# A change to a kernel

A Trainium2 kernel in Tile. Each change is traced through the code before it is run; then its result is given, and at the end why.

## The inputs

From the reference program:

~~~python
D_MODEL = 1024
BATCH = 1
SEQ = 256
DEPTH = 2
CTX_LEN = 256
GRID_W = 64
D_FF = 2816
N_MOD = 9
EPS = 1e-6
D_MIX = 1024
F_GROUPS = 4
F_GROUP_DIM = 64
F_W = F_GROUPS * F_GROUP_DIM
CONV_HEADS = 4
CONV_HEAD_DIM = 64
CONV_W = CONV_HEADS * CONV_HEAD_DIM
CONV_K = 3
MLA_HEADS = 8
QK_NOPE = 64
QK_ROPE = 32
V_DIM = 64
Q_LORA = 384
KV_LORA = 256
MLA_OUT = MLA_HEADS * V_DIM
ROPE_BASE = 10000.0
AXIS_ROPE = QK_ROPE // 2
Q_BLOCK = 128
ATTN_SCALE = (QK_NOPE + QK_ROPE) ** -0.5
OFF_F = 0
OFF_CB = OFF_F + F_W
OFF_CC = OFF_CB + CONV_W
OFF_CX = OFF_CC + CONV_W
OFF_Q = OFF_CX + CONV_W
OFF_KV = OFF_Q + Q_LORA
OFF_KR = OFF_KV + KV_LORA
IN_COLS = OFF_KR + QK_ROPE
kernel_name = "hybrid_fourier_conv_mla_macaron_dit"
_drawn_inputs = setup_inputs
def setup_inputs(seed: int = 0) -> dict:
    key = jax.random.key(seed)
    ks = jax.random.split(key, 24)
    L, D = DEPTH, D_MODEL
    def nrm(k, shape, scale):
        return jax.random.normal(k, shape, jnp.float32) * scale
    def gain(k, shape):
        return 1.0 + 0.02 * jax.random.normal(k, shape, jnp.float32)
    return {
        "x": nrm(ks[0], (BATCH, SEQ, D), 1.0),
        "c": nrm(ks[1], (BATCH, D), 1.0),
        "ctx": nrm(ks[2], (BATCH, CTX_LEN, D), 1.0),
        "c_ctx": nrm(ks[3], (D,), 1.0),
        "w_mod": nrm(ks[4], (L, D, N_MOD * D), 0.5 * D ** -0.5),
        "b_mod": nrm(ks[5], (L, N_MOD * D), 0.02),
        "ffn1_norm": gain(ks[6], (L, D)),
        "ffn1_w_in": nrm(ks[7], (L, D, 2 * D_FF), D ** -0.5),
        "ffn1_w_out": nrm(ks[8], (L, D_FF, D), D_FF ** -0.5),
        "mix_norm": gain(ks[9], (L, D)),
        "w_in": nrm(ks[10], (L, D, IN_COLS), D ** -0.5),
        "conv_w": nrm(ks[11], (L, CONV_K, CONV_W), CONV_K ** -0.5),
        "q_norm": gain(ks[12], (L, Q_LORA)),
        "w_uq": nrm(ks[13], (L, Q_LORA, MLA_HEADS * (QK_NOPE + QK_ROPE)), Q_LORA ** -0.5),
        "kv_norm": gain(ks[14], (L, KV_LORA)),
        "w_ukv": nrm(ks[15], (L, KV_LORA, MLA_HEADS * (QK_NOPE + V_DIM)), KV_LORA ** -0.5),
        "w_out": nrm(ks[16], (L, D_MIX, D), D_MIX ** -0.5),
        "ffn2_norm": gain(ks[17], (L, D)),
        "ffn2_w_in": nrm(ks[18], (L, D, 2 * D_FF), D ** -0.5),
        "ffn2_w_out": nrm(ks[19], (L, D_FF, D), D_FF ** -0.5),
        "final_norm": gain(ks[20], (D,)),
    }
def setup_inputs(seed=0):
    import zlib
    import numpy as np
    out = dict(_drawn_inputs(seed))
    spreads = {}
    factors = {'ctx': 3.698,
     'ffn1_norm': 8.0,
     'mix_norm': 5.768,
     'q_norm': 41.082,
     'kv_norm': 48.456,
     'ffn2_norm': 45.338,
     'final_norm': 8.786}
    for name, (base, spread) in spreads.items():
        noise = np.random.default_rng([zlib.crc32(name.encode()), seed]).standard_normal(out[name].shape)
        drawn = base * np.exp(spread * noise) if base else spread * noise
        out[name] = __import__('jax').numpy.asarray(drawn.astype(out[name].dtype))
    for name, factor in factors.items():
        out[name] = (out[name] * factor).astype(out[name].dtype)
    return out
~~~

## The kernel

This version passes the check below.

~~~python
from contextlib import ExitStack
import numpy as np
import concourse.bass as bass
import concourse.tile as tile
from concourse import mybir
F32 = mybir.dt.float32
F32R = mybir.dt.float32r
I32 = mybir.dt.int32
AF = mybir.ActivationFunctionType
ALU = mybir.AluOpType
AX = mybir.AxisListType
PSUM = bass.MemoryType.PSUM
P = 128
D = 1024
NT = 256
DEPTH = 2
D_FF = 2816
NJ = D_FF // P
KD = D // P
HEADS = 8
NOPE, ROPE, VD = 64, 32, 64
Q_LORA, KV_LORA = 384, 256
KQ, KKV = Q_LORA // P, KV_LORA // P
GRID_W = 64
EPS = 1e-6
SCALE = (NOPE + ROPE) ** -0.5
THIRDS = ((0, 8), (8, 15), (15, 22))
NSV = 107
SV_B, SV_F1, SV_MX, SV_F2, SV_Q, SV_KV, SV_CONV = 0, 72, 80, 88, 96, 99, 101
HALVES = ((0, 256), (256, 512))
R2 = 60
STG = 3
NST = 2
def emit(ctx, tc, io):
    nc = tc.nc
    pe, dve, act, pool, sp = nc.tensor, nc.vector, nc.scalar, nc.gpsimd, nc.sync
    cpool = ctx.enter_context(tc.tile_pool(name="cpool", bufs=1))
    sbp = ctx.enter_context(tc.tile_pool(name="sbp", bufs=1))
    psp = ctx.enter_context(tc.tile_pool(name="psp", bufs=1, space=PSUM))
    cnt = [0]
    def nm(s):
        cnt[0] += 1
        return f"{s}{cnt[0]}"
    def r2(dt=F32R, w=512):
        return sbp.tile([P, w], dt, tag="r2", bufs=R2, name=nm("r"))
    def r1():
        return sbp.tile([P, 256], F32, tag="r1", bufs=8, name=nm("h"))
    def hl(n):
        if n <= 256:
            t = r2()
            return t[:, :256], t[:, 256:512]
        return r2(), r2()
    def small(shape, dt=F32):
        return sbp.tile(shape, dt, tag="sm", bufs=32, name=nm("s"), padded_shape=[P, 2])
    def mmps():
        return psp.tile([P, 512], F32, tag="mm", bufs=6, name=nm("p"))
    def auxps():
        return psp.tile([P, 512], F32, tag="aux", bufs=1, name=nm("x"))
    X = [cpool.tile([P, 512], F32, name=f"X{k}", tag=f"X{k}") for k in range(KD)]
    sv = cpool.tile([P, DEPTH, NSV], F32, name="sv")
    fng = cpool.tile([P, KD], F32, name="fng")
    cT = cpool.tile([P, KD, 2], F32, name="cT")
    ident = cpool.tile([P, P], F32, name="ident")
    m4 = cpool.tile([P, P], F32, name="m4")
    qmask = cpool.tile([P, 2], F32, name="qmask")
    ones = cpool.tile([P, 1], F32, name="ones")
    sp.dma_start(out=cT, in_=io["cT"])
    sp.dma_start(out=sv, in_=io["sv"])
    sp.dma_start(out=ident, in_=io["ident"])
    for k in range(KD):
        sp.dma_start(out=X[k], in_=io["xT"][:, k])
    sp.dma_start(out=m4, in_=io["m4"])
    sp.dma_start(out=qmask, in_=io["qmask"])
    sp.dma_start(out=fng, in_=io["fng"])
    dve.memset(ones, 1.0)
    sc = cpool.tile([P, KD, 32], F32, name="sc")
    dve.memset(sc, 0.0)
    act.activation(sc[:, :, 0:2], cT, AF.Silu)
    modc = [cpool.tile([P, 2, 72], F32, name=f"modc{l}", tag=f"modc{l}") for l in range(DEPTH)]
    Gs = [[cpool.tile([P, 2, KD], F32, name=f"G{l}{i}", tag=f"G{l}{i}") for i in range(3)] for l in range(DEPTH)]
    hg = [[cpool.tile([P, 2, KD], F32, name=f"hg{l}{i}", tag=f"hg{l}{i}") for i in range(3)] for l in range(DEPTH)]
    def load(src, w):
        t = sbp.tile([P, 2048], F32, tag="raw", bufs=3, name=nm("w"))
        sp.dma_start(out=t[:, :w], in_=src)
        return t
    def split(raw, o, w):
        h = sbp.tile([P, 1024], F32R, tag="wh", bufs=4, name=nm("wh"))
        l = sbp.tile([P, 1024], F32R, tag="wl", bufs=4, name=nm("wl"))
        act.copy(h[:, :w], raw[:, o:o + w])
        dve.tensor_tensor(out=l[:, :w], in0=raw[:, o:o + w], in1=h[:, :w].bitcast(F32), op=ALU.subtract)
        return h, l
    def load_split(src, widths):
        raw = load(src, sum(widths))
        out, o = [], 0
        for w in widths:
            out.append(split(raw, o, w))
            o += w
        return out
    def mm3(ps, w, x, start, stop):
        (wh, wl), (xh, xl) = w, x
        pe.matmul(ps, wh, xh, start=start, stop=False)
        pe.matmul(ps, wh, xl, start=False, stop=False)
        pe.matmul(ps, wl, xh, start=False, stop=stop)
    def wsl(u, k, n=P):
        return u[0][:, k * n:(k + 1) * n], u[1][:, k * n:(k + 1) * n]
    def xsl(t, a, b):
        return t[0][:, a:b], t[1][:, a:b]
    def acc_mm(ps, unit, xs, a, b, koff=0, n=P):
        nk = len(xs)
        for k in range(nk):
            mm3(ps, wsl(unit, koff + k, n), xsl(xs[k], a, b), k == 0, k == nk - 1)
    def hl_from(src, h, l):
        act.copy(h, src)
        dve.tensor_tensor(out=l, in0=src, in1=h.bitcast(F32), op=ALU.subtract)
    def mod_cols(l, c0, n, view):
        for v in range(2):
            dve.tensor_tensor(out=modc[l][:, v, c0:c0 + n], in0=view(v),
                              in1=sv[:, l, SV_B + c0:SV_B + c0 + n], op=ALU.add)
    def mod_G(l, i, k0=0, k1=KD):
        for v in range(2):
            c0 = (3 * i + 1) * 8
            g0 = (SV_F1, SV_MX, SV_F2)[i]
            dve.scalar_tensor_tensor(
                out=Gs[l][i][:, v, k0:k1], in0=modc[l][:, v, c0 + k0:c0 + k1], scalar=1.0,
                in1=sv[:, l, g0 + k0:g0 + k1], op0=ALU.add, op1=ALU.mult)
    def mod_gate(l, i):
        dve.tensor_scalar(hg[l][i], modc[l][:, :, (3 * i + 2) * 8:(3 * i + 3) * 8],
                          1.0 if i == 1 else 0.5, None, op0=ALU.mult)
    def mod_group(l, g):
        nch = 4 if g < 4 else 2
        np_ = nch * 32
        ps = psp.tile([P, 512], F32, tag="mod", bufs=1, name=nm("m"))
        for k in range(KD):
            raw = load(io["wmod"][l, g, k] if g < 4 else io["wmod4"][l, k], nch * 512)
            for j in range(nch):
                pe.matmul(ps[32 * j:32 * j + 32, :], sc[:, k], raw[:, j * 512:(j + 1) * 512],
                          start=(k == 0), stop=(k == KD - 1), tile_position=(0, 32 * j))
            if k < KD - 1:
                yield
        row = r2(F32)
        act.copy(row[:np_], ps[:np_])
        pt = auxps()
        for b in range(4):
            pe.transpose(pt[:, b * np_:(b + 1) * np_], row[:np_, b * P:(b + 1) * P], ident[:np_, :np_])
        src = pt[:, :4 * np_].rearrange("p (b j e) -> p j b e", b=4, e=32)
        for v in range(2):
            c0, n = g * 16, 4 * nch
            dve.tensor_tensor(out=modc[l][:, v, c0:c0 + n].rearrange("p (j b) -> p j b", b=4),
                              in0=src[:, :, :, v],
                              in1=sv[:, l, SV_B + c0:SV_B + c0 + n].rearrange("p (j b) -> p j b", b=4),
                              op=ALU.add)
        if g == 0:
            mod_G(l, 0)
        if g == 1:
            mod_gate(l, 0)
        if g == 2:
            mod_G(l, 1)
            mod_gate(l, 1)
        if g == 3:
            mod_G(l, 2)
        if g == 4:
            mod_gate(l, 2)
        yield
    def mod_first(q):
        ps = psp.tile([P, 512], F32, tag="mod", bufs=1, name=nm("m"))
        for hf in range(2):
            raw = load(io["wmod0"][q, hf], 2048)
            for j in range(4):
                pe.matmul(ps[32 * j:32 * j + 32, :], sc[:, hf * 4 + j], raw[:, j * 512:(j + 1) * 512],
                          start=(hf == 0), stop=(hf == 1), tile_position=(0, 32 * j))
        row = r2(F32)
        act.copy(row, ps)
        pt = auxps()
        for b in range(4):
            pe.transpose(pt[:, b * P:(b + 1) * P], row[:, b * P:(b + 1) * P], ident)
        red = sbp.tile([P, 4, 2], F32, tag="red", bufs=2, name=nm("e"))
        dve.tensor_reduce(out=red, in_=pt.rearrange("p (b j e) -> p b e j", b=4, e=32)[:, :, 0:2, :],
                          axis=AX.X, op=ALU.add)
        for w in range(2):
            for v in range(2):
                c0 = w * 8 + 2 * q
                dve.tensor_tensor(out=modc[0][:, v, c0:c0 + 2], in0=red[:, 2 * w:2 * w + 2, v],
                                  in1=sv[:, 0, SV_B + c0:SV_B + c0 + 2], op=ALU.add)
        mod_G(0, 0, 2 * q, 2 * q + 2)
    def mod_stream():
        for l in range(DEPTH):
            for g in range(1 if l == 0 else 0, 5):
                for k, _ in enumerate(mod_group(l, g)):
                    yield l * 5 + g if k == KD - 1 else -1
    mods = mod_stream()
    mod_done = [0]
    def mod_step():
        r = next(mods, None)
        if r is not None and r >= 0:
            mod_done[0] = r
    def mod_until(l, g):
        while mod_done[0] < l * 5 + g:
            mod_step()
    class Stats:
        def __init__(self):
            self.acc = {}
        def add(self, t, s):
            a, b = HALVES[s]
            if s not in self.acc:
                self.acc[s] = r1()
                act.activation(self.acc[s], t[:, a:b], AF.Square)
            else:
                sq = r1()
                act.activation(sq, t[:, a:b], AF.Square)
                dve.tensor_tensor(out=self.acc[s], in0=self.acc[s], in1=sq, op=ALU.add)
        def rb(self, s, n, alloc=auxps):
            acc = self.acc.pop(s)
            ps = alloc()
            for tt in range(2):
                pe.matmul(ps[:, tt:tt + 1], acc[:, tt * P:(tt + 1) * P], ones, start=True, stop=True)
            v = small([P, 2])
            dve.tensor_scalar(v, ps[:, 0:2], 1.0 / n, EPS, op0=ALU.mult, op1=ALU.add)
            ih = small([P, 2], I32)
            dve.tensor_scalar(ih, v.bitcast(I32), 1, None, op0=ALU.logical_shift_right)
            y = small([P, 2])
            dve.tensor_scalar(y.bitcast(I32), ih, -1, 0x5F3759DF, op0=ALU.mult, op1=ALU.add)
            for _ in range(3):
                t1 = small([P, 2])
                dve.scalar_tensor_tensor(out=t1, in0=y, scalar=-0.5, in1=y, op0=ALU.mult, op1=ALU.mult)
                t2 = small([P, 2])
                dve.tensor_tensor(out=t2, in0=t1, in1=v, op=ALU.mult)
                y2 = small([P, 2])
                dve.scalar_tensor_tensor(out=y2, in0=t2, scalar=1.5, in1=y, op0=ALU.add, op1=ALU.mult)
                y = y2
            rb = ps[:, P:P + 256]
            for tt in range(2):
                pe.matmul(rb[:, tt * P:(tt + 1) * P], y[:, tt:tt + 1].to_broadcast([P, P]), ident,
                          start=True, stop=True)
            return rb
    def modulate(st, l, i, s, h):
        a, b = HALVES[s]
        rb = st.rb(s, D)
        for k in range(KD):
            t = r1()
            dve.scalar_tensor_tensor(out=t, in0=X[k][:, a:b], scalar=Gs[l][i][:, s, k:k + 1],
                                     in1=rb, op0=ALU.mult, op1=ALU.mult)
            sh = modc[l][:, s, 3 * i * 8 + k:3 * i * 8 + k + 1]
            act.activation(h[k][0][:, a:b], t, AF.Identity, bias=sh)
            dve.scalar_tensor_tensor(out=h[k][1][:, a:b], in0=t, scalar=sh,
                                     in1=h[k][0][:, a:b].bitcast(F32), op0=ALU.add, op1=ALU.subtract)
    def gain_norm(st, src, goff, l, s, out, n):
        a, b = HALVES[s]
        rb = st.rb(s, n, mmps)
        for k, t0 in enumerate(src):
            t = r1()
            dve.scalar_tensor_tensor(out=t, in0=t0[:, a:b], scalar=sv[:, l, goff + k:goff + k + 1],
                                     in1=rb, op0=ALU.mult, op1=ALU.mult)
            hl_from(t, out[k][0][:, a:b], out[k][1][:, a:b])
    def new_h():
        return [hl(512) for _ in range(KD)]
    def update(ps, pa, m, s, gate, st):
        a, b = HALVES[s]
        dve.scalar_tensor_tensor(out=X[m][:, a:b], in0=ps[:, pa:pa + 256], scalar=gate[:, s, m:m + 1],
                                 in1=X[m][:, a:b], op0=ALU.mult, op1=ALU.add)
        if st is not None:
            st.add(X[m], s)
    def proj_out(unit, xs, gate, st, ss, stagger):
        lead = 8 - stagger if len(ss) == 2 else 8
        w = {}
        for m in range(lead):
            ps = mmps()
            u, ko = unit(m)
            acc_mm(ps[:, :256 * len(ss)], u, xs, 0, 256 * len(ss), ko)
            for s in ss:
                update(ps, 256 * s, m, s, gate, st)
        for m in range(lead, 8):
            w[m] = unit(m)
        for s in ss:
            a, b = HALVES[s]
            for m in range(lead, 8):
                ps = mmps()
                acc_mm(ps[:, :256], w[m][0], xs, a, b, w[m][1])
                update(ps, 0, m, s, gate, st)
    def unit_cache(src, nk, per, step=None):
        got = {}
        def unit(m):
            i = m // per
            if i not in got:
                if step is not None:
                    step()
                us = load_split(src(i // 2), [per * nk * P] * 2)
                got[i // 2 * 2], got[i // 2 * 2 + 1] = us
            return got[i], (m % per) * nk
        return unit
    def ffn(l, i, st, ss, want, stagger, nstag):
        win = io["f1in" if i == 0 else "f2in"]
        wo = io["f1out" if i == 0 else "f2out"]
        n = 256 * len(ss)
        h = new_h() if n == 512 else [hl(256) for _ in range(KD)]
        acts = [None] * NJ
        if len(ss) == 1:
            nstag = 0
        def gu(j, a, b, u):
            pg, pu = mmps(), mmps()
            acc_mm(pg[:, :b - a], u[0], h, a, b)
            acc_mm(pu[:, :b - a], u[1], h, a, b)
            sg, av = r2(F32), r2(F32)
            act.activation(sg[:, :b - a], pg[:, :b - a], AF.Silu)
            dve.tensor_tensor(out=av[:, :b - a], in0=sg[:, :b - a], in1=pu[:, :b - a], op=ALU.mult)
            hl_from(av[:, :b - a], acts[j][0][:, a:b], acts[j][1][:, a:b])
        def out_third(t, last):
            k0, k1 = THIRDS[t]
            if t == 0:
                mod_until(l, 1 if i == 0 else 4)
            unit = unit_cache(lambda mp: wo[t][l, mp], k1 - k0, 1)
            proj_out(unit, [acts[k] for k in range(k0, k1)], hg[l][i], want if last else None, ss,
                     stagger if last else 0)
        for s in ss:
            modulate(st, l, i, s, h)
        us = {}
        for j in range(nstag):
            us[j] = load_split(win[l, j], [1024, 1024])
            acts[j] = hl(n)
        for s in ss:
            for j in range(nstag):
                gu(j, *HALVES[s], us[j])
        done = 0
        for j in range(nstag):
            mod_step()
        for j in range(nstag, NJ):
            u = load_split(win[l, j], [1024, 1024])
            acts[j] = hl(n)
            gu(j, 0, n, u)
            mod_step()
            if done < 2 and j == THIRDS[done][1]:
                out_third(done, False)
                done += 1
        out_third(2, True)
    def mix(l, st, want, stagger):
        last = l == DEPTH - 1
        ss = (0, 1)
        qs = (0,) if last else (0, 1)
        nq = 256 * len(qs)
        h = new_h()
        for s in ss:
            modulate(st, l, 1, s, h)
        wtile_ = unit_cache(lambda i: io["win"][l, i], KD, 1)
        def wtile(t):
            return wtile_(t)[0]
        def wmm(t, n):
            ps = mmps()
            acc_mm(ps[:, :n], wtile(t), h, 0, n)
            return ps
        lat = [r2(F32) for _ in range(KQ + KKV)]
        stq, stkv = Stats(), Stats()
        first = 2
        pss = {}
        for s in ss:
            a, b = HALVES[s]
            for t in range(first):
                pss[t, s] = mmps()
                acc_mm(pss[t, s][:, :256], wtile(t), h, a, b)
                act.copy(lat[t][:, a:b], pss[t, s][:, :256])
                (stkv if t < KKV else stq).add(lat[t], s)
        for t in range(first, KQ + KKV):
            nn = 512 if t < KKV else nq
            ps = wmm(t, nn)
            act.copy(lat[t][:, :nn], ps[:, :nn])
            for s in ss if t < KKV else qs:
                (stkv if t < KKV else stq).add(lat[t], s)
        ta = r2(F32)
        sp.dma_start(out=ta, in_=io["ropek"])
        ps = wmm(5, 512)
        ka = r2(F32)
        dve.tensor_tensor(out=ka, in0=ps, in1=ta, op=ALU.mult)
        hkv = [(r2(), r2()) for _ in range(KKV)]
        for s in ss:
            gain_norm(stkv, lat[:KKV], SV_KV, l, s, hkv, KV_LORA)
        hq = [hl(nq) for _ in range(KQ)]
        for s in qs:
            gain_norm(stq, lat[KKV:], SV_Q, l, s, hq, Q_LORA)
        psk = mmps()
        pe.matmul(psk, m4, ka, start=True, stop=True)
        kset = []
        for _ in range(2):
            e, o = (r2(), r2()), (r2(), r2())
            hl_from(psk[64:128], e[0][64:128], e[1][64:128])
            hl_from(psk[0:64], o[0][0:64], o[1][0:64])
            kset.append((e, o))
        mixed = {}
        fh = []
        for t in (6, 7):
            ps = wmm(t, nq)
            f = hl(nq)
            hl_from(ps[:, :nq], f[0][:, :nq], f[1][:, :nq])
            fh.append(f)
        gcs, uu = [], []
        for t in (8, 9):
            ps = wmm(t, nq)
            g = r2(F32)
            act.copy(g[:, :nq], ps[:, :nq])
            gcs.append(g)
        for t in (10, 11):
            ps = wmm(t, nq)
            u = r2(F32)
            dve.tensor_tensor(out=u[:, :nq], in0=gcs[t - 10][:, :nq], in1=ps[:, :nq], op=ALU.mult)
            uu.append(u)
        for t in (12, 13):
            c = t - 12
            u = uu[c]
            cw = [sv[:, l, SV_CONV + k * 2 + c:SV_CONV + k * 2 + c + 1] for k in range(3)]
            y = r2(F32)
            dve.tensor_scalar(y[:, :nq], u[:, :nq], cw[1], None, op0=ALU.mult)
            for s in qs:
                a, b = HALVES[s]
                dve.scalar_tensor_tensor(out=y[:, a + 1:b], in0=u[:, a:b - 1], scalar=cw[0],
                                         in1=y[:, a + 1:b], op0=ALU.mult, op1=ALU.add)
                dve.scalar_tensor_tensor(out=y[:, a:b - 1], in0=u[:, a + 1:b], scalar=cw[2],
                                         in1=y[:, a:b - 1], op0=ALU.mult, op1=ALU.add)
            ps = wmm(t, nq)
            yv = r2(F32)
            dve.tensor_tensor(out=yv[:, :nq], in0=y[:, :nq], in1=ps[:, :nq], op=ALU.mult)
            cv = hl(nq)
            hl_from(yv[:, :nq], cv[0][:, :nq], cv[1][:, :nq])
            mixed[2 + c] = cv
        d64, csn = load_split(io["dft"], [256, 1024])
        ys = {}
        for s in qs:
            for tt in range(2):
                ps = mmps()
                c0 = s * 256 + tt * P
                for ft in range(2):
                    mm3(ps[:, ft * 256:(ft + 1) * 256], xsl(fh[ft], c0, c0 + P), xsl(d64, 0, 256), True, True)
                y = (r2(), r2())
                hl_from(ps, y[0], y[1])
                ys[s, tt] = y
        for ft in range(2):
            mixed[ft] = hl(nq)
        for s in qs:
            a, b = HALVES[s]
            for ft in range(2):
                ps = mmps()
                for i, (tt, cs) in enumerate(((0, 0), (0, 1), (1, 0), (1, 1))):
                    o = ft * 256 + cs * P
                    c = (tt * 2 + cs) * 256
                    mm3(ps[:, :256], xsl(ys[s, tt], o, o + P), xsl(csn, c, c + 256), i == 0, i == 3)
                hl_from(ps[:, :256], mixed[ft][0][:, a:b], mixed[ft][1][:, a:b])
        proj_out(unit_cache(lambda i: io["wout"][l, 0, i], 4, 2), [mixed[k] for k in range(4)], hg[l][1], None, qs, 0)
        wk, wv = load_split(io["wukv"][l], [1024, 1024])
        vv = []
        for kt in range(4):
            ps = mmps()
            for k in range(KKV):
                mm3(ps, xsl(hkv[k], kt * P, (kt + 1) * P), wsl(wv, k, 512), k == 0, k == KKV - 1)
            v = (r2(), r2())
            hl_from(ps, v[0], v[1])
            vv.append(v)
        tab = r2(F32)
        sp.dma_start(out=tab, in_=io["ropeq"])
        att = []
        for pr in range(HEADS // 2):
            ps = mmps()
            acc_mm(ps, wk, hkv, 0, 512, koff=pr * KKV)
            ke, ko = kset[pr % 2]
            hl_from(ps[0:64], ke[0][0:64], ke[1][0:64])
            hl_from(ps[64:128], ko[0][64:128], ko[1][64:128])
            if pr % 2 == 0:
                wqs = load_split(io["wuq"][l, pr // 2], [2 * KQ * P] * 2)
            wq = wqs[pr % 2]
            m = hl(nq)
            att.append(m)
            for e in range(2):
                kk = (ke, ko)[e]
                ps = mmps()
                acc_mm(ps[:, :nq], wq, hq, 0, nq, koff=e * KQ)
                qf = r2(F32)
                dve.tensor_tensor(out=qf[:, :256], in0=ps[:, :256], in1=tab[:, e * 256:(e + 1) * 256], op=ALU.mult)
                if nq > 256:
                    dve.tensor_scalar(qf[:, 256:], ps[:, 256:], qmask[:, e:e + 1], None, op0=ALU.mult)
                q = hl(nq)
                hl_from(qf[:, :nq], q[0][:, :nq], q[1][:, :nq])
                for s in qs:
                    k0 = 0 if s == 0 else 256
                    nk = 512 - k0
                    nkt = nk // P
                    a, b = HALVES[s]
                    pn = []
                    for qt in range(2):
                        c0 = a + qt * P
                        ps = mmps()
                        mm3(ps[:, :nk], xsl(q, c0, c0 + P), xsl(kk, k0, 512), True, True)
                        mx = small([P, 1])
                        dve.tensor_reduce(out=mx, in_=ps[:, :nk], axis=AX.X, op=ALU.max)
                        nb = small([P, 1])
                        dve.tensor_scalar(nb, mx, -SCALE, None, op0=ALU.mult)
                        ex = r2(F32)
                        sm = small([P, 1])
                        act.activation(ex[:, :nk], ps[:, :nk], AF.Exp, bias=nb, scale=SCALE, accum_out=sm)
                        rs = small([P, 1])
                        dve.reciprocal(out=rs, in_=sm)
                        pool.tensor_scalar(ex[:, :nk], ex[:, :nk], rs, 1.0, op0=ALU.mult, op1=ALU.mult)
                        pn.append(ex)
                    pts = []
                    for bk in range(nkt // 2):
                        pt = mmps()
                        for kt in range(2):
                            for qt in range(2):
                                o = kt * 256 + qt * P
                                pe.transpose(pt[:, o:o + P], pn[qt][:, (bk * 2 + kt) * P:(bk * 2 + kt + 1) * P], ident)
                        t = (r2(), r2())
                        hl_from(pt, t[0], t[1])
                        pts.append(t)
                    po = mmps()
                    for kt in range(nkt):
                        mm3(po[:, :256], xsl(vv[k0 // P + kt], pr * P, (pr + 1) * P),
                            xsl(pts[kt // 2], (kt % 2) * 256, (kt % 2) * 256 + 256), kt == 0, kt == nkt - 1)
                    r0 = e * 64
                    hl_from(po[r0:r0 + 64, :256], m[0][r0:r0 + 64, a:b], m[1][r0:r0 + 64, a:b])
        proj_out(unit_cache(lambda i: io["wout"][l, 1, i], 4, 2), att, hg[l][1], want, qs, stagger)
    st = Stats()
    for k in range(KD):
        for s in range(2):
            st.add(X[k], s)
    for q in range(4):
        mod_first(q)
    for l in range(DEPTH):
        last = l == DEPTH - 1
        st2 = Stats()
        mod_until(l, 0)
        ffn(l, 0, st, (0, 1), st2, STG, 0 if l == 0 else NST)
        st = Stats()
        mod_until(l, 2)
        mix(l, st2, st, STG)
        st2 = Stats()
        mod_until(l, 3)
        ffn(l, 2, st, (0,) if last else (0, 1), st2, STG, NST)
        st = st2
    rb = st.rb(0, D)
    for k in range(KD):
        o = r1()
        dve.scalar_tensor_tensor(out=o, in0=X[k][:, :256], scalar=fng[:, k:k + 1], in1=rb,
                                 op0=ALU.mult, op1=ALU.mult)
        sp.dma_start(out=io["out"][k], in_=o)
def _constants():
    f = np.float32
    ident = np.eye(P, dtype=f)
    r = np.arange(P)
    m4 = ((r[:, None] < 64) & (r[:, None] % 32 == r[None, :] % 32)).astype(f)
    rows = NT // GRID_W
    inv = f(1.0) / (f(10000.0) ** (np.arange(0, 16, 2, dtype=f) / f(16)))
    row = np.repeat(np.arange(rows), GRID_W).astype(f)
    col = np.tile(np.arange(GRID_W), rows).astype(f)
    ang = np.stack([row[:, None] * inv, col[:, None] * inv], axis=1).astype(f)
    cos, sin = np.cos(ang).astype(f), np.sin(ang).astype(f)
    cr, sr = np.zeros((32, NT), f), np.zeros((32, NT), f)
    for a in range(2):
        for hf in range(2):
            for i in range(8):
                cr[a * 16 + hf * 8 + i] = cos[:, a, i]
                sr[a * 16 + hf * 8 + i] = -sin[:, a, i] if hf == 0 else sin[:, a, i]
    o32, z32, o64 = np.ones((32, NT), f), np.zeros((32, NT), f), np.ones((64, NT), f)
    ropek = np.concatenate([np.concatenate([cr, sr, cr, sr]), np.concatenate([o32, z32, o32, z32])], 1)
    ropeq = np.concatenate([np.concatenate([o64, cr, sr]), np.concatenate([cr, sr, o64])], 1)
    e1, e0 = np.ones(32, f), np.zeros(32, f)
    qmask = np.stack([np.concatenate([e1, e1, e1, e0]), np.concatenate([e1, e0, e1, e1])], 1)
    k64 = np.arange(64)
    a64 = 2 * np.pi * ((k64[:, None] * k64[None]) % 64) / 64
    c64, s64 = np.cos(a64), np.sin(a64)
    z = np.zeros((64, 64))
    d64 = np.concatenate([np.block([[c64, z], [z, c64]]), np.block([[s64, z], [z, s64]])], 1)
    t = np.arange(NT)
    an = 2 * np.pi * ((t[:, None] * t[None]) % NT) / NT
    cn, sn = np.cos(an) / 128, -np.sin(an) / 128
    csn = np.stack([cn.reshape(2, P, NT), sn.reshape(2, P, NT)], 2)
    csn = csn.transpose(1, 0, 2, 3).reshape(P, 1024)
    dft = np.concatenate([d64, csn], 1).astype(f)
    return dict(ident=ident, m4=m4, ropek=np.ascontiguousarray(ropek), ropeq=ropeq, qmask=qmask, dft=dft)
def _layout(v):
    c = np.ascontiguousarray
    L = DEPTH
    out = {}
    xt = np.concatenate([v["x"][0], v["ctx"][0]], 0).T
    out["xT"] = c(xt.reshape(KD, P, 512).transpose(1, 0, 2))
    out["cT"] = c(np.stack([v["c"][0], v["c_ctx"]], 1).reshape(KD, P, 2).transpose(1, 0, 2))
    col = lambda a: a.reshape(L, -1, P)
    sv = np.concatenate([col(v["b_mod"]), col(v["ffn1_norm"]), col(v["mix_norm"]), col(v["ffn2_norm"]),
                         col(v["q_norm"]), col(v["kv_norm"]), col(v["conv_w"])], 1)
    out["sv"] = c(sv.transpose(2, 0, 1))
    out["fng"] = c(v["final_norm"].reshape(KD, P).T)
    wm = v["w_mod"].reshape(L, KD, P, 9 * D)
    out["wmod"] = c(wm[..., :8192].reshape(L, KD, P, 4, 2048).transpose(0, 3, 1, 2, 4))
    out["wmod4"] = c(wm[..., 8192:])
    w0 = wm[0][..., :2048].reshape(2, 4, P, 2, 4, 256)
    out["wmod0"] = c(w0.transpose(4, 0, 2, 1, 3, 5).reshape(4, 2, P, 2048))
    for i in (1, 2):
        out[f"f{i}in"] = c(v[f"ffn{i}_w_in"].reshape(L, KD, P, 2, NJ, P).transpose(0, 4, 2, 3, 1, 5)
                           .reshape(L, NJ, P, 2048))
        wo = v[f"ffn{i}_w_out"].reshape(L, NJ, P, 4, 2, P)
        for t, (a, b) in enumerate(THIRDS):
            out[f"f{i}out{t}"] = c(wo[:, a:b].transpose(0, 3, 2, 4, 1, 5).reshape(L, 4, P, 2 * (b - a) * P))
    rot = np.concatenate([np.arange(16 * a + 8 * (1 - h), 16 * a + 8 * (1 - h) + 8) for a in range(2) for h in range(2)])
    kr = 1664 + np.arange(32)
    krt = 1664 + rot
    cols = np.concatenate([1408 + np.arange(256), 1024 + np.arange(384), kr, krt, kr, krt, np.arange(256),
                           512 + np.arange(512), 256 + np.arange(256)])
    win = v["w_in"][:, :, cols].reshape(L, KD, P, 7, 2, P)
    out["win"] = c(win.transpose(0, 3, 2, 4, 1, 5).reshape(L, 7, P, 2048))
    qc = []
    for h in range(HEADS):
        n, r = h * 96 + np.arange(64), h * 96 + 64 + np.arange(32)
        rt = h * 96 + 64 + rot
        qc.append(np.concatenate([n, r, rt] if h % 2 == 0 else [r, rt, n]))
    wq = v["w_uq"][:, :, np.concatenate(qc)].reshape(L, KQ, P, 4, 2, P)
    wq = wq.transpose(0, 3, 2, 4, 1, 5).reshape(L, 2, 2, P, 2 * KQ * P)
    out["wuq"] = c(wq.transpose(0, 1, 3, 2, 4).reshape(L, 2, P, 4 * KQ * P))
    wk = v["w_ukv"].reshape(L, KKV, P, HEADS, 2, 64)
    uk = wk[..., 0, :].reshape(L, KKV, P, 4, P).transpose(0, 2, 3, 1, 4).reshape(L, P, 1024)
    uv = wk[..., 1, :].reshape(L, KKV, P, 512).transpose(0, 2, 1, 3).reshape(L, P, 1024)
    out["wukv"] = c(np.concatenate([uk, uv], 2))
    out["wout"] = c(v["w_out"].reshape(L, 2, 4, P, 2, 4, P).transpose(0, 1, 4, 3, 5, 2, 6).reshape(L, 2, 2, P, 2048))
    return out
def kernel(**inputs):
    import concourse.bacc as _bacc
    from concourse.bass_utils import run_bass_kernel_spmd as _run
    nc = _bacc.Bacc("TRN2", target_bir_lowering=False, num_devices=1)
    arrays = _layout({k: np.asarray(a) for k, a in inputs.items()})
    arrays.update(_constants())
    arrays = {f"in_{k}": a for k, a in arrays.items()}
    io = {k[3:]: nc.dram_tensor(k, a.shape, mybir.dt.from_np(a.dtype), kind="ExternalInput").ap()
          for k, a in arrays.items()}
    for i in (1, 2):
        io[f"f{i}out"] = [io[f"f{i}out{t}"] for t in range(3)]
    io["out"] = nc.dram_tensor("out", (KD, P, NT), F32, kind="ExternalOutput").ap()
    with tile.TileContext(nc) as tc, ExitStack() as ctx:
        emit(ctx, tc, io)
    r = _run(nc, [arrays], core_ids=[0])
    return np.ascontiguousarray(r.results[0]["out"].reshape(D, NT).T)[None]
~~~

## The check

Each version is built for the chip and then run in the instruction-level simulator with its race detector on. The run must end, and the outputs must be finite and agree with the reference within bounds. A version can fail by a data race, a semaphore race, a deadlock, NaN or inf, wrong values, a read of memory that it has not written, or a refusal by the build. The simulator fills memory that was never written with NaN and refuses most reads of bytes that still belong to an earlier tile. Tile gives a tile its slot at its first write; tiles of one tag take their slots in the order in which the code first writes them, while other ready work may be reordered; a deadlock over slots is found when the kernel is built.

## Change 1, to the kernel above

~~~diff
--- before.py
+++ after.py
@@ -31,6 +31,7 @@
 R2 = 60
 STG = 3
 NST = 2
+LAG = 2
 def emit(ctx, tc, io):
     nc = tc.nc
     pe, dve, act, pool, sp = nc.tensor, nc.vector, nc.scalar, nc.gpsimd, nc.sync
@@ -54,8 +55,8 @@
         return sbp.tile(shape, dt, tag="sm", bufs=32, name=nm("s"), padded_shape=[P, 2])
     def mmps():
         return psp.tile([P, 512], F32, tag="mm", bufs=6, name=nm("p"))
-    def auxps():
-        return psp.tile([P, 512], F32, tag="aux", bufs=1, name=nm("x"))
+    def auxps(tag="aux"):
+        return psp.tile([P, 512], F32, tag=tag, bufs=1, name=nm("x"))
     X = [cpool.tile([P, 512], F32, name=f"X{k}", tag=f"X{k}") for k in range(KD)]
     sv = cpool.tile([P, DEPTH, NSV], F32, name="sv")
     fng = cpool.tile([P, KD], F32, name="fng")
@@ -129,7 +130,7 @@
     def mod_group(l, g):
         nch = 4 if g < 4 else 2
         np_ = nch * 32
-        ps = psp.tile([P, 512], F32, tag="mod", bufs=1, name=nm("m"))
+        ps = auxps("mod")
         for k in range(KD):
             raw = load(io["wmod"][l, g, k] if g < 4 else io["wmod4"][l, k], nch * 512)
             for j in range(nch):
@@ -162,7 +163,7 @@
             mod_gate(l, 2)
         yield
     def mod_first(q):
-        ps = psp.tile([P, 512], F32, tag="mod", bufs=1, name=nm("m"))
+        ps = auxps("mod")
         for hf in range(2):
             raw = load(io["wmod0"][q, hf], 2048)
             for j in range(4):
@@ -452,65 +453,83 @@
             vv.append(v)
         tab = r2(F32)
         sp.dma_start(out=tab, in_=io["ropeq"])
-        att = []
-        for pr in range(HEADS // 2):
-            ps = mmps()
-            acc_mm(ps, wk, hkv, 0, 512, koff=pr * KKV)
-            ke, ko = kset[pr % 2]
-            hl_from(ps[0:64], ke[0][0:64], ke[1][0:64])
-            hl_from(ps[64:128], ko[0][64:128], ko[1][64:128])
-            if pr % 2 == 0:
-                wqs = load_split(io["wuq"][l, pr // 2], [2 * KQ * P] * 2)
-            wq = wqs[pr % 2]
-            m = hl(nq)
-            att.append(m)
-            for e in range(2):
-                kk = (ke, ko)[e]
+        att, wqs, qk = [], {}, {}
+        def prep(pr, e):
+            if e == 0:
+                ps = auxps("mod")
+                acc_mm(ps, wk, hkv, 0, 512, koff=pr * KKV)
+                ke, ko = kset[pr % 2]
+                hl_from(ps[0:64], ke[0][0:64], ke[1][0:64])
+                hl_from(ps[64:128], ko[0][64:128], ko[1][64:128])
+                if pr % 2 == 0:
+                    wqs[pr], wqs[pr + 1] = load_split(io["wuq"][l, pr // 2], [2 * KQ * P] * 2)
+                att.append(hl(nq))
+            ps = auxps("mod")
+            acc_mm(ps[:, :nq], wqs[pr], hq, 0, nq, koff=e * KQ)
+            qf = r2(F32)
+            dve.tensor_tensor(out=qf[:, :256], in0=ps[:, :256], in1=tab[:, e * 256:(e + 1) * 256], op=ALU.mult)
+            if nq > 256:
+                dve.tensor_scalar(qf[:, 256:], ps[:, 256:], qmask[:, e:e + 1], None, op0=ALU.mult)
+            q = hl(nq)
+            hl_from(qf[:, :nq], q[0][:, :nq], q[1][:, :nq])
+            qk[pr, e] = q, kset[pr % 2][e]
+        def scores(pr, e, s):
+            q, kk = qk[pr, e]
+            k0, a = s * 256, s * 256
+            nk = 512 - k0
+            pn = []
+            for qt in range(2):
+                c0 = a + qt * P
                 ps = mmps()
-                acc_mm(ps[:, :nq], wq, hq, 0, nq, koff=e * KQ)
-                qf = r2(F32)
-                dve.tensor_tensor(out=qf[:, :256], in0=ps[:, :256], in1=tab[:, e * 256:(e + 1) * 256], op=ALU.mult)
-                if nq > 256:
-                    dve.tensor_scalar(qf[:, 256:], ps[:, 256:], qmask[:, e:e + 1], None, op0=ALU.mult)
-                q = hl(nq)
-                hl_from(qf[:, :nq], q[0][:, :nq], q[1][:, :nq])
-                for s in qs:
-                    k0 = 0 if s == 0 else 256
-                    nk = 512 - k0
-                    nkt = nk // P
-                    a, b = HALVES[s]
-                    pn = []
+                mm3(ps[:, :nk], xsl(q, c0, c0 + P), xsl(kk, k0, 512), True, True)
+                mx = small([P, 1])
+                dve.tensor_reduce(out=mx, in_=ps[:, :nk], axis=AX.X, op=ALU.max)
+                nb = small([P, 1])
+                dve.tensor_scalar(nb, mx, -SCALE, None, op0=ALU.mult)
+                ex = r2(F32)
+                sm = small([P, 1])
+                act.activation(ex[:, :nk], ps[:, :nk], AF.Exp, bias=nb, scale=SCALE, accum_out=sm)
+                rs = small([P, 1])
+                dve.reciprocal(out=rs, in_=sm)
+                pool.tensor_scalar(ex[:, :nk], ex[:, :nk], rs, 1.0, op0=ALU.mult, op1=ALU.mult)
+                pn.append(ex)
+            return pn
+        def turn(s, pn):
+            pts = []
+            for bk in range(1 if s else 2):
+                pt = mmps()
+                for kt in range(2):
                     for qt in range(2):
-                        c0 = a + qt * P
-                        ps = mmps()
-                        mm3(ps[:, :nk], xsl(q, c0, c0 + P), xsl(kk, k0, 512), True, True)
-                        mx = small([P, 1])
-                        dve.tensor_reduce(out=mx, in_=ps[:, :nk], axis=AX.X, op=ALU.max)
-                        nb = small([P, 1])
-                        dve.tensor_scalar(nb, mx, -SCALE, None, op0=ALU.mult)
-                        ex = r2(F32)
-                        sm = small([P, 1])
-                        act.activation(ex[:, :nk], ps[:, :nk], AF.Exp, bias=nb, scale=SCALE, accum_out=sm)
-                        rs = small([P, 1])
-                        dve.reciprocal(out=rs, in_=sm)
-                        pool.tensor_scalar(ex[:, :nk], ex[:, :nk], rs, 1.0, op0=ALU.mult, op1=ALU.mult)
-                        pn.append(ex)
-                    pts = []
-                    for bk in range(nkt // 2):
-                        pt = mmps()
-                        for kt in range(2):
-                            for qt in range(2):
-                                o = kt * 256 + qt * P
-                                pe.transpose(pt[:, o:o + P], pn[qt][:, (bk * 2 + kt) * P:(bk * 2 + kt + 1) * P], ident)
-                        t = (r2(), r2())
-                        hl_from(pt, t[0], t[1])
-                        pts.append(t)
-                    po = mmps()
-                    for kt in range(nkt):
-                        mm3(po[:, :256], xsl(vv[k0 // P + kt], pr * P, (pr + 1) * P),
-                            xsl(pts[kt // 2], (kt % 2) * 256, (kt % 2) * 256 + 256), kt == 0, kt == nkt - 1)
-                    r0 = e * 64
-                    hl_from(po[r0:r0 + 64, :256], m[0][r0:r0 + 64, a:b], m[1][r0:r0 + 64, a:b])
+                        o = kt * 256 + qt * P
+                        pe.transpose(pt[:, o:o + P], pn[qt][:, (bk * 2 + kt) * P:(bk * 2 + kt + 1) * P], ident)
+                t = (r2(), r2())
+                hl_from(pt, t[0], t[1])
+                pts.append(t)
+            return pts
+        def values(pr, e, s, pts):
+            a, b = HALVES[s]
+            kt0 = 2 * s
+            po = auxps()
+            for kt in range(kt0, 4):
+                i = kt - kt0
+                mm3(po[:, :256], xsl(vv[kt], pr * P, (pr + 1) * P),
+                    xsl(pts[i // 2], (i % 2) * 256, (i % 2) * 256 + 256), kt == kt0, kt == 3)
+            r0, m = e * 64, att[pr]
+            hl_from(po[r0:r0 + 64, :256], m[0][r0:r0 + 64, a:b], m[1][r0:r0 + 64, a:b])
+        heads = [(pr, e) for pr in range(HEADS // 2) for e in range(2)]
+        units = [(pr, e, s) for pr, e in heads for s in qs]
+        pns, ptss = {}, {}
+        prep(*heads[0])
+        nu = len(units)
+        for i in range(nu + LAG + 1):
+            if i < nu:
+                if i % len(qs) == 0 and i // len(qs) + 1 < HEADS:
+                    prep(*heads[i // len(qs) + 1])
+                pns[i] = scores(*units[i])
+            if 0 <= i - LAG < nu:
+                ptss[i - LAG] = turn(units[i - LAG][2], pns.pop(i - LAG))
+            if 0 <= i - LAG - 1 < nu:
+                values(*units[i - LAG - 1], ptss.pop(i - LAG - 1))
         proj_out(unit_cache(lambda i: io["wout"][l, 1, i], 4, 2), att, hg[l][1], want, qs, stagger)
     st = Stats()
     for k in range(KD):
~~~

### Trace

1. The diff, hunk by hunk.
 - `LAG = 2`: new constant.
 - `auxps(tag="aux")`: PSUM helper takes a tag, `bufs=1` for each.
 - `mod_group` and `mod_first`: `ps = auxps("mod")`, same shape, tag and buffer count as before.
 - Attention loop split into `prep` (tag "mod", twice when `e == 0`), `scores` (tag "mm"), `turn` (tag "mm") and `values` (tag "aux"). Dicts `wqs`, `qk`, `pns`, `ptss`; list `att`.
 - Driver: `prep` one head ahead, `turn` two units behind, `values` three behind.

2. PSUM space. Tags: "mm" 6 banks, "aux" 1, "mod" 1, each `[P, 512]` F32 = 2 KiB, one bank. That makes 8 of 8 as before; the Trainium skill gives 8 banks per partition. Space closes.

3. Driver indices, layer 0: `qs=(0,1)`, 16 units, loop `range(19)`. i=0: `prep(0,1)`, `scores(0,0,0)`. i=1: `scores(0,0,1)`. i=2: `prep(1,0)`, `scores(0,1,0)`, `turn` of unit 0. i=3: `scores(0,1,1)`, `turn` 1, `values` 0. i=14: `14//2+1 = 8`, not below `HEADS`, so no prep. i=18: only `values` of unit 15. Each `pop` finds its key. Layer 1: 8 units, prep at i=0..6, last at i=10. Every `qk` entry exists before `scores` reads it.

4. Is `kset[pr % 2]` overwritten too early? `prep(2,0)` is traced at i=6, head index 4, and writes `kset[0]`. Its previous readers are the scores of heads (0,0) and (0,1), units 0..3, traced at i=0..3. `turn` and `values` do not touch `kk`. The writes come later in program order than the reads, and Tile tracks the WAR. No fault there.

5. Values by shape: `k0 = a = s*256`. For s=0, nk=512, two transposed blocks, kt 0..3. For s=1, nk=256, one block, kt 2..3, `i` = 0..1. `kt == kt0` starts the group and `kt == 3` stops it. These match the removed loop's `vv[k0 // P + kt]`. `hl_from(po[r0:r0 + 64, :256], ...)` keeps partitions matched, and ScalarE and VectorE may read PSUM.

6. r2 slots, layer 0, during attention: hkv 4, hq 6, kset 8, vv 8, tab 1, att at most 8: 35. In flight: q of two heads 4, qf 1, pn of three units 6, pts of two units 8: 19. Total 54 of 60. `h` and `mixed` have had their last readers by then. The r2 count alone does not stall.

7. Who else owns the "mod" bank? `mod_group` allocates one tile, then yields between its K steps: `if k < KD - 1: yield` gives 7 yields, plus a final one, 8 steps for each group. The tile is written at step 1 and last read at step 8 by `act.copy(row[:np_], ps[:np_])`. Between steps the tile is live. Is a group open when `mix` begins?

8. Count for layer 0. `mod_first` uses separate tiles and finishes each inside its call. `mod_until(0, 0)` does nothing, since `mod_done` is 0. `ffn(0, 0, ...)` gets `nstag = 0`, so the loop over j = 0..21 calls `mod_step()` 22 times. At j=8 `out_third(0)` calls `mod_until(0, 1)`; 9 steps are done and group 1 finished at step 8, so nothing is added. Steps 1..8 are group 1, 9..16 group 2, 17..22 the first 6 steps of group 3. Then `mod_until(l, 2)` finds `mod_done` = 2 and adds none. So at `mix` entry group (0,3) has k = 0..5 accumulated in the single "mod" bank, with k = 6, 7 and its copy outstanding.

9. Does `mix` step the stream? Its `unit_cache` calls pass no `step`, and no `mod_step` or `mod_until` stands in it. The outstanding steps come from `mod_until(l, 3)`, traced after `mix` returns.

10. `prep(0,0)` takes `ps = auxps("mod")` and its first matmul must write it. The tag has one slot, held by group (0,3)'s tile, first written in the ffn. A release depends on all accessors, and the last is the `act.copy` at step 8 of that group. The prep matmul therefore waits on that copy.

11. Can the scheduler run steps 7 and 8 early and break the wait? The copy writes `row = r2(F32)`. r2 tiles are first written in code order, so `row` comes after every r2 tile of the attention, among them `qf`, which is written from `prep`'s PSUM tile. So the copy waits for `qf`, `qf` for prep's matmul, prep's matmul for the slot, the slot for the copy: a cycle.

12. A second, independent closure: steps 7 and 8 need raw loads. Raw order is wukv, wuq[0], wuq[1], wout 0, wout 1, then k=6. With `bufs=3`, one of wuq[1], wout 0, wout 1 must be freed by being split. "wh" has 4 slots: wk (read until `prep(3,0)`), wq0, wq1, and wq2 after wv frees. wq3 finds none, so raw wuq[1] stays held and k=6 cannot load. The group's matmuls stall too.

13. In the old code the attention's PSUM tiles came from `mmps()`, whose tiles are never left open across `mix`; the "mod" bank could stay open harmlessly. The change removes that separation.

14. Remaining places: "aux" in `values` is traced after its `Stats.rb` users in `modulate` have ended, and nothing holds it open. `small` takes 4 tiles for each query tile out of 32, all read inside `scores`. `pool.tensor_scalar` acts on SBUF only. None of these fails earlier.

15. Weighing: the slot cycle on "mod" arises in layer 0, is independent of timing since the step count is fixed at 22, and has no escaping order. It should be found while slots are assigned at build, before anything runs. Forecast: deadlock.

Verdict before the run: it deadlocks (chance of passing: 3 in 100).

### Result

The version deadlocked.

~~~text
DeadlockException: Deadlock detected!
Tile w1128_5369 (needed by I-5370, InstDMACopy from kernel.py::85) is waiting for a slot of tag 'raw' of pool 'sbp' (bufs=3); all of that tag's slots are held by w1092_5145, w1109_5237, w878_4456.
Tile x757_4080 (needed by I-4081, InstMatmult from kernel.py::102) is waiting for a slot of tag 'mod' of pool 'psp' (bufs=1); all of that tag's slots are held by x364_2171.
Tile wh881_4462 (needed by I-4464, InstTensorCopy from kernel.py::90) is waiting for a slot of tag 'wh' of pool 'sbp' (bufs=4); all of that tag's slots are held by wh740_4026, wh759_4093, wh761_4097, wh879_4458.
If the tiles on a line above must be live at the same time, raise bufs= for their tag or give some of them another tag.
  line 648, in kernel: with tile.TileContext(nc) as tc, ExitStack() as ctx:
~~~

## Trying a fix

Steps 8 to 12 found it: x757 is the matmul tile of `prep(0, 0)`, x364 the open group (0,3), w1128 its k = 6 load, wh881 the hi half of wq3. A repair must close every group before `mix`; layer 1 would enter with (1,4) open, so both layers need index 4.

~~~diff
--- before.py
+++ after.py
@@ -544,5 +544,5 @@
         ffn(l, 0, st, (0, 1), st2, STG, 0 if l == 0 else NST)
         st = Stats()
-        mod_until(l, 2)
+        mod_until(l, 4)
         mix(l, st2, st, STG)
         st2 = Stats()
~~~

Layer 0 enters `mix` after 32 steps, with group (0,4) closed. The next ffn adds 22, leaving (1,2) with six; the first ffn of layer 1 needs only 18 more, so the stream is exhausted. The "mod" bank is free in both attentions, and wq0 and wq1 are released before wq3 needs a slot. Peak r2 use is about 54 of 60. The remaining risk is an ordering fault in the new pipeline that the deadlock hid. Chance of passing: 92 in 100.

The patched version passed the check.

The run confirms that the build now gets past slot assignment and that the values pass; the patched version was not run on a chip. The patch cures the fault and keeps the pipeline. "both layers need index 4" is false: by the step count, index 3 suffices in layer 0, where it gives 24 steps and closes group (0,3). Index 4 moves group (0,4) ahead of `mix` needlessly. "A repair must close every group before `mix`" is false too: `prep` could instead take `mmps()`, as the attention did before the change, though that was not run.

## Why change 1 failed

A tag with `bufs=1` has one slot, which passes on only after the last use of the tile in it, and tiles of one tag are first written in code order. The count of slots comes from the code, and both rules come from Tile. The change made `prep` take the "mod" slot while group (0,3) held it. The k = 6 load of that group waited for a "raw" slot, which needed the split of wq3, which needed a "wh" slot that only the stalled `prep` matmuls could free. Before the change the attention took its PSUM tiles from `mmps()`, so a modulation group could stay open across `mix` without holding anything that the attention needed.

On a chip. The build stops while the instructions are being ordered, so no program exists and nothing reaches a chip.

The trace in hindsight. The forecast of a deadlock was right. Steps 7 to 12 decided it: steps 7 to 10 give the wait, and steps 11 and 12 close it into a ring.

Step 6 is false in its layer 0 sum: "pts of two units 8". Adjacent units there alternate s, giving 4 + 2 = 6, so in flight is 17, not 19, and the total 52, not "54 of 60"; the conclusion stands.

Step 12 holds, with its closure independent of step 11's r2 route only: it needs the same stalled `prep` calls, and it is the ring the message prints. Step 11's r2 route is sound by the ordering rule but is not named by the message.

To carry over. When a change gives new work a tag that a generator also uses, count the generator's steps to the point of the new write, in every layer, and see whether its open tile leaves a slot free. If it does not, and the tile's last read is traced only later, look for a chain through slots or data by which the outstanding steps wait on the new work. With such a chain the build deadlocks; without one the scheduler may still run those steps first.
